# A change to a kernel

A Trainium2 kernel in raw Bass. Each change is traced through the code before it is run; then its result is given, and at the end why.

## The inputs

From the reference program:

~~~python
D_MODEL = 1024
BATCH = 1
SEQ = 1024
DEPTH = 1
MIX_WIDTH = 512
N_BRANCH = 4
MLA_HEADS = 8
QK_NOPE = 64
QK_ROPE = 32
V_HEAD = 64
Q_LORA = 384
KV_LORA = 256
ROPE_THETA = 10000.0
Q_BLOCK = 128
POOL_WINDOWS = (2, 4, 8, 16)
POOL_GROUP = MIX_WIDTH // 4
SSD_HEADS = 8
SSD_HEADDIM = 64
SSD_GROUPS = 2
SSD_STATE = 64
SSD_CHUNK = 128
CONV_WIDTH = 4
SSD_XBC = SSD_HEADS * SSD_HEADDIM + 2 * SSD_GROUPS * SSD_STATE
LRU_BLOCKS = 8
LRU_BLOCK = MIX_WIDTH // LRU_BLOCKS
LRU_C = 8.0
D_FF = 4 * D_MODEL
PLE_DIM = 256
EPS = 1e-6
SPLIT_SIZES = (Q_LORA, KV_LORA, QK_ROPE,
               MIX_WIDTH,
               MIX_WIDTH, SSD_XBC, SSD_HEADS,
               MIX_WIDTH, MIX_WIDTH,
               N_BRANCH * D_MODEL)
IN_COLS = sum(SPLIT_SIZES)
GRID_W = 64
CTX_LEN = 256
CHUNK = 64
GLA_HEADS = 4
GLA_DK = 64
GLA_DV = 128
GLA_GATE_RANK = 16
GLA_GATE_TAU = 16.0
RET_HEADS = 4
RET_DK = 128
RET_DV = 128
RET_GAMMA_EXP0 = 5
ROPE_BASE = 10000.0
N_EXPERTS = 16
EXPERT_FF = 1408
def setup_inputs(seed=0):
    out = dict(first_inputs(seed))
    for name, value in second_inputs(seed + 1).items():
        if name != "x":
            out[name + "_2"] = value
    return out
def setup_inputs(seed=0):
    import zlib
    import numpy as np
    out = dict(_drawn_inputs(seed))
    spreads = {}
    factors = {'q_norm': 8.0,
     'kv_norm': 8.0,
     'ssd_conv_b': 7.222,
     'lru_conv_b': 3.253,
     'lru_b_a': 64.0,
     'lru_b_i': 64.0,
     'g_ple': 7.845,
     'norm1_w_2': 4.745,
     'gla_gate_b_2': 5.283,
     'gla_norm_w_2': 8.0,
     'ret_norm_w_2': 8.0,
     'norm2_w_2': 6.914}
    for name, (base, spread) in spreads.items():
        noise = np.random.default_rng([zlib.crc32(name.encode()), seed]).standard_normal(out[name].shape)
        drawn = base * np.exp(spread * noise) if base else spread * noise
        out[name] = jnp.asarray(drawn.astype(out[name].dtype))
    for name, factor in factors.items():
        out[name] = (out[name] * factor).astype(out[name].dtype)
    return out
~~~

## The kernel

This version passes the check below. Parts that the changes do not touch are left out, as marked.

~~~python
from contextlib import ExitStack
import numpy as np
import concourse.bass as bass
from concourse import mybir
F32 = mybir.dt.float32
F32R = mybir.dt.float32r
I32 = mybir.dt.int32
U32 = mybir.dt.uint32
ALU = mybir.AluOpType
AF = mybir.ActivationFunctionType
AX = mybir.AxisListType
EPS = 1e-6
T = 1024
S = 1280
# ... lines 15 to 20 left out
def offsets(table):
    out, at = {}, 0
# ... lines 23 to 31 left out
        self.at, self.holder, self.strict = {}, {}, False
# ... lines 33 to 36 left out
    def bank(self, b, *event):
        was = self.holder.get(b, ("none",))
        self.holder[b] = event
        return self(*was)
# ... lines 41 to 43 left out
    def up(self, *event):
        self.n += self.by
        if event:
            self.count.at[event] = (self.sem, self.n)
        return self.sem, self.by
# ... lines 49 to 55 left out
    def wait_ge(self, sem, value):
        return self
    def then_inc(self, sem, by):
        return self
# ... lines 60 to 67 left out
        self.gen, self.at, self.u = gen, at, 0
    def fill(self, n, *point, least=0):
        for _ in range(n):
# ... lines 71 to 73 left out
        self.at[point] = self.u
# ... lines 75 to 77 left out
        self.at[point] = 10 ** 6
# ... lines 79 to 81 left out
        self.at[point] = self.u
class Follow:
    def __init__(self, gen, at):
        self.gen, self.at, self.u = gen, at, 0
# ... lines 86 to 90 left out
def program(nc, I, out):
    ctx = ExitStack()
    on = Count()
# ... lines 94 to 97 left out
    def dma_sem(name):
        return sem("dma_" + name, 16)
    base = {}
    def sb(name, n, dt=F32, c=ctx, p=128):
        base[name] = nc.sbuf_base
        return c.enter_context(nc.sbuf_tensor(name, [p, n], dt))[:, :]
    def scratch(name, shape):
        return nc.dram_tensor(name, shape, F32, kind="Internal").ap()
    D_u = scratch("D_u", [22, 128, T])
    D_g = scratch("D_g", [32, 128, T])
    D_y = scratch("D_y", [16, 128, T])
    D_dt = scratch("D_dt", [8, T])
    D_xb = scratch("D_xb", [8, 128, T])
    D_v = scratch("D_v", [29, 128, 1280])
    D_o = scratch("D_o", [8, 128, T])
# ... lines 113 to 118 stand in the diff
    warm = sb("warm", 1)
    bank = [ctx.enter_context(nc.psum_tensor(f"bank{i}", [128, 512], F32))[:, :] for i in range(8)]
    def pr(name, i=0, n=1):
        return par[:, PO[name][0] + i:PO[name][0] + i + n]
    def cn(name, a=0, b=None):
        o, n = CO[name]
        src, o = (con, o) if o < NCON1 else (con2[0], o - NCON1)
        return src[:, o + a:o + (n if b is None else b)]
    ident, ones = cn("ident"), cn("ones")
    def half(h):
        return slice(h * 512, h * 512 + 512)
# ... lines 130 to 134 left out
    WH, WL = sb("WH", 2048, F32R), sb("WL", 2048, F32R)
    WR = sb("WR", 3 * 1024)
    stg = sb("stg", 2048)
    res = sb("res", 8 * T)
    aq2 = sb("aq2", 2 * T)
    acq, ac2 = aq2[:, 0:T], aq2[:, T:2 * T]
    md = sb("md", 96)
    mod = md.rearrange("p (m s) -> p m s", s=2)
    cs_ = sb("cs_", 24)
    cf = sb("cf", 16)
    sb("XH_pad", 8, c=c1)
    XH, XL = sb("XH", 8 * T, F32R, c1), sb("XL", 8 * T, F32R, c1)
    first = on.first = sem("first").sem
    def xc(j):
        return res[:, j * T:(j + 1) * T]
    def xs(size, hi=None, lo=None, off=0):
        hi, lo = (XH, XL) if hi is None else (hi, lo)
# ... lines 152 to 165 stand in the diff
    def w_load(e, n):
        if n >= NT:
            return
        src, K = tiles[n]
        if n >= 3:
            e.wait_ge(*on("w_lo", n - 3))
        e.dma_start(WR[:, n % 3 * 1024:n % 3 * 1024 + K * 128], src).then_inc(*w_raw[n % 3].up("w_raw", n))
    def w_split_hi(e, n):
        if n >= NT:
            return
        m = tiles[n][1] * 128
        raw, hi = WR[:, n % 3 * 1024:n % 3 * 1024 + m], WH[:, n % 2 * 1024:n % 2 * 1024 + m]
        if n >= 2:
            e.wait_ge(*on("w_used", n - 2))
        e.wait_ge(*on("w_raw", n))
        e.activation(hi, raw, AF.Copy).then_inc(*w_hi.up("w_hi", n))
    def w_split_lo(e, n):
        if n >= NT:
            return
        m = tiles[n][1] * 128
        raw, hi = WR[:, n % 3 * 1024:n % 3 * 1024 + m], WH[:, n % 2 * 1024:n % 2 * 1024 + m]
        e.wait_ge(*on("w_hi", n))
        e.tensor_tensor(WL[:, n % 2 * 1024:n % 2 * 1024 + m], raw, hi.bitcast(F32), ALU.subtract).then_inc(
            *w_lo.up("w_lo", n))
    def gemm_steps(e, n, x, a, b, bk, last, at_k=None):
        K, j = tiles[n][1], n % 2 * 1024
        e.wait_ge(*on("w_lo", n))
        for k in range(K):
            whi, wlo = (w[:, j + k * 128:j + k * 128 + 128] for w in (WH, WL))
            xhi, xlo = x(k, a, b)
# ... lines 196 to 205 left out
    def gemm(*args):
        for _ in gemm_steps(*args):
            pass
# ... lines 209 to 235 left out
    sq = sb("sq", 2 * T, c=c0)
# ... lines 237 to 518 left out
        e.activation(cosT, tB, AF.Sin, scale=0.5).then_inc(*mla_act.up("mla.trig"))
# ... lines 520 to 596 left out
        V = mla_dve
# ... lines 598 to 664 left out
        for _ in steps:
            pass
    def attention_scale_dve(e, i, u):
        V = mla_dve
# ... lines 669 to 685 left out
        V = mla_dve
# ... lines 687 to 703 left out
        e.activation(t1, t1, AF.Exp, scale=-1.0).then_inc(*A.up(*key, "exp"))
# ... lines 705 to 729 left out
        for _ in log1p_steps(*args):
# ... lines 731 to 891 left out
        V = ssd_dve
# ... lines 893 to 907 left out
        A = ssd_act
# ... lines 909 to 962 left out
        V = ssd_dve
# ... lines 964 to 1032 left out
        V = ssd_dve
# ... lines 1034 to 1101 left out
        A = lru_act
# ... lines 1103 to 1132 left out
        V = lru_dve
# ... lines 1134 to 1213 left out
    def pool_act(e, st):
        for g in range(4):
            st.upto("pool", g)
            for k in range(2):
# ... lines 1218 to 1220 left out
                e.activation(tj(yo, g % 2)[:, half(k)], bank[B_S[g % 2][k]][:, :], AF.Copy,
                             scale=pr("pool_scale", g)).then_inc(*pl_act.up("pl.y", g, k))
    def pool_dve(e, st):
        V = pl_dve
# ... lines 1225 to 1247 left out
    YH, YL = sb("YH", 8 * T, F32R, c2), sb("YL", 8 * T, F32R, c2)
# ... lines 1249 to 1254 left out
    br_act, br_dve, br_pool = sem("act_branch"), sem("dve_branch"), sem("pool_branch")
    ff_pe, ff_act, ff_dve, ff_pool = sem("pe_ff"), sem("act_ff"), sem("dve_ff"), sem("pool_ff")
    pl2_act, pl2_dve, pl2_pool = sem("act_ple"), sem("dve_ple"), sem("pool_ple")
    d_gate = [dma_sem(f"gate{i}") for i in range(3)]
    d_yin = [dma_sem(f"y_in{i}") for i in range(4)]
# ... lines 1260 to 1265 stand in the diff
        return stg[:, i % 2 * 512:i % 2 * 512 + 512]
    rN = stg[:, T:2 * T]
# ... lines 1268 to 1278 left out
    def branch_sp(e):
# ... lines 1280 to 1294 left out
        for m in range(8):
            for h in range(2):
# ... lines 1297 to 1303 stand in the diff
            e.wait_ge(*on("br.ylo", n - 4))
        e.dma_start(tj(yr, n % 4), D_y[n]).then_inc(*d_yin[n % 4].up("br.y", n))
    def branch_pe(e):
        for n in range(32):
            b, m = divmod(n, 8)
            off = b % 2 * 4 * T
            for h in range(2):
                bk = (2 * n + h) % 8
                e.wait_ge(*on.bank(bk, "br.ev", n, h))
                gemm(e, 60 + n, xs(T, off=off), h * 512, h * 512 + 512, bk, h == 1,
                     (lambda k: e.wait_ge(*on("br.ylo", 4 * b + k))) if m + h == 0 else None)
        for m in range(8):
            for h in range(2):
                bk = (2 * m + h) % 8
                e.wait_ge(*on.bank(bk, "wo.ev", m, h))
                gemm(e, N_OUT + m, xs(T), h * 512, h * 512 + 512, bk, h == 1,
                     (lambda k: e.wait_ge(*on("wo.lo", h, k))) if m == 0 else None)
    def branch_y_act(e, b, j):
# ... lines 1322 to 1326 left out
        e.activation(XH[:, o:o + T], tj(yr, n % 4), AF.Copy).then_inc(*br_act.up("br.yhi", n))
    def branch_act(e):
# ... lines 1329 to 1332 left out
        for n in range(32):
            b, m = divmod(n, 8)
            w_split_hi(e, 62 + n)
# ... lines 1336 to 1338 left out
        for h in range(2):
            for j in range(8):
                o = j * T + h * 512
                e.wait_ge(*on("br.acc", 24 + j, h))
                e.wait_ge(*on("w_used", 91))
# ... lines 1344 to 1353 stand in the diff
        e.activation(YH[:, o:o + 512], xc(m)[:, half(h)], AF.Copy, scale=pr(gain, m)).then_inc(*A.up(nxt + ".hi", h, m))
    def next_lo(e, V, nxt, gain, m, h):
        o = m * T + h * 512
        e.wait_ge(*on(nxt + ".hi", h, m))
        e.scalar_tensor_tensor(YL[:, o:o + 512], xc(m)[:, half(h)], pr(gain, m), YH[:, o:o + 512].bitcast(F32),
                               ALU.mult, ALU.subtract).then_inc(*V.up(nxt + ".lo", h, m))
    def sum_sq_act(e, A, key, m, h):
        q = 2 * m + h
        e.wait_ge(*on(key + ".res", m, h))
        if m:
            if q >= 6:
                e.wait_ge(*on(key + ".q_free", q - 4))
            e.activation(q_slot(q), xc(m)[:, half(h)], AF.Square).then_inc(*A.up(key + ".sq", m, h))
        else:
            e.activation(acq[:, half(h)], xc(m)[:, half(h)], AF.Square).then_inc(*A.up(key + ".sq", m, h))
    def branch_dve(e):
        V = br_dve
# ... lines 1371 to 1380 left out
        for n in range(32):
# ... lines 1382 to 1386 left out
            for h in range(2):
                bk = (2 * n + h) % 8
# ... lines 1389 to 1397 left out
        def low(h, j):
            if j % 2 == 0:
                o = j * T + h * 512
                e.wait_ge(*on("wo.hi", h, j))
                e.tensor_tensor(XL[:, o:o + 512], mrg[:, o:o + 512], XH[:, o:o + 512].bitcast(F32),
                                ALU.subtract).then_inc(*V.up("wo.lo", h, j))
# ... lines 1404 to 1406 left out
        for m in range(8):
            for h in range(2):
                e.wait_ge(*on("gemm", N_OUT + m, h * 512))
                e.wait_ge(*on("wo.x", m, h))
                e.scalar_tensor_tensor(xc(m)[:, half(h)], bank[(2 * m + h) % 8][:, :], 0.5, ac2[:, half(h)],
                                       ALU.mult, ALU.add).then_inc(*V.up("wo.ev", m, h))
                on.at["wo.res", m, h] = on.at["wo.ev", m, h]
# ... lines 1414 to 1420 stand in the diff
        if 2 <= q < 16:
            e.wait_ge(*on(key + ".sq", q // 2, q % 2))
            a = acq[:, half(q % 2)]
            e.tensor_tensor(a, a, q_slot(q), ALU.add).then_inc(*V.up(key + ".q_free", q))
            on.at[key + ".sum",] = on.at[key + ".q_free", q]
    def branch_pool(e):
        for n in range(32):
            w_split_lo(e, 62 + n)
        for h in range(2):
            for j in range(1, 8, 2):
                o = j * T + h * 512
                e.wait_ge(*on("wo.hi", h, j))
# ... lines 1433 to 1466 stand in the diff
                        e.wait_ge(*on("ada.diag", i))
                        e.wait_ge(*on.bank(4 + 2 * i + h, "ada.ev", 47, i))
                        for k in range(4):
                            o = (4 * h + k) * 128
# ... lines 1471 to 1563 stand in the diff
        e.dma_start(pT, I["pT"]).then_inc(*d_p.up("pT"))
        for t in range(16):
            w_load(e, N_PLE + t + 3)
    def ple_pe(e):
        for m in range(8):
            for two in range(2):
                if two and m == 0:
                    e.wait_ge(*on("ple.plo", 3))
                for h in range(2):
                    bk = (4 * m + 2 * two + h) % 8
                    e.wait_ge(*on.bank(bk, "ple.ev", m, two, h))
                    gemm(e, N_PLE + 2 * m + two, xs(T, PH, PL) if two else xs(T, YH, YL), h * 512, h * 512 + 512, bk,
                         h == 1, (lambda k: e.wait_ge(*on("ple.lo", h, k))) if m == 0 and not two else None)
# ... lines 1577 to 1579 left out
        A = pl2_act
# ... lines 1581 to 1606 left out
    def ple_dve(e):
        V = pl2_dve
# ... lines 1609 to 1618 left out
        for m in range(8):
# ... lines 1620 to 1627 left out
            for h in range(2):
                q, rs = q_slot(h), xc(m)[:, half(h)]
# ... lines 1630 to 1634 left out
                e.scalar_tensor_tensor(rs, q, 0.5, rs, ALU.mult, ALU.add).then_inc(*V.up("ple.res", m, h))
# ... lines 1636 to 1638 left out
    def ple_pool(e):
        for t in range(16):
            w_split_lo(e, N_PLE + t + 2)
# ... lines 1642 to 1644 left out
    XH2, XL2 = sb("XH2", 8 * S, F32R, cX), sb("XL2", 8 * S, F32R, cX)
    hb_, cx = sb("hb_", 2 * T, c=c2), sb("cx", 8 * 256, c=c2)
    rc_, rr_, gc = sb("rc_", 768, c=c2), sb("rr_", T, c=c2), sb("gc", 8, c=c2)
# ... lines 1648 to 1655 stand in the diff
    IN2_UNITS = [(n, k) for n in range(29) for k in range(len(SEG[n]))]
    IN2_UNITS[:4] = [(0, 0), (1, 0), (0, 1), (1, 1)]
    def in2_bank(n, s):
        return s % 2 + 2 * (n == 1)
    def upto_v(*ms):
        return sum(len(s) for s in SEG[:1 + max(1, *(order2.index(m) for m in ms))])
    def in2_pe(e):
        for u, (n, s) in enumerate(IN2_UNITS):
# ... lines 1664 to 1737 left out
    CX_SQ = {3: (ac2[:, 0:512], 0, 512), 5: (ac2[:, 512:1024], 512, 1024), 7: (rc_[:, 0:512], 1024, 1536),
             9: (rc_[:, 512:768], 1536, 1792), 11: (stg2[:, 1024:1280], 1792, 2048)}
    def fin_act(e, st):
        A = f_act
# ... lines 1742 to 1754 left out
        for i in range(16):
# ... lines 1756 to 1760 left out
            if i in CX_SQ:
                e.wait_ge(*on("cx"))
                to, a, b = CX_SQ[i]
# ... lines 1764 to 1777 left out
    def fin_dve(e, st):
        V = f_dve
# ... lines 1780 to 1816 left out
        for j in range(8):
# ... lines 1818 to 1822 left out
            e.tensor_scalar(cj, cj, mod[:, j, 1:2], None, ALU.add).then_inc(*V.up("cx.x", j))
            e.wait_ge(*on("cx.hi", j))
            e.tensor_tensor(XL2[:, j * S + T:j * S + S], cj, XH2[:, j * S + T:j * S + S].bitcast(F32),
                            ALU.subtract).then_inc(*V.up("cx.lo", j))
        for j in range(8):
            st.upto("xb", j)
            e.scalar_tensor_tensor(xc(j), xc(j), pr("g_final", j), acq, ALU.mult, ALU.mult).then_inc(*V.up("xb", j))
# ... lines 1830 to 1836 left out
    gz = [gke[:, 0:T], gST[:, 256:1280]]
    c.close()
# ... lines 1839 to 1845 stand in the diff
    RD = [(rc, d) for rc in range(2) for d in range(2)]
    def vtile(e, m):
# ... lines 1848 to 1851 left out
    def gla_sp(e, st):
# ... lines 1853 to 1855 left out
        e.dma_start(ggw[0:32, :], I["gla_gw"]).then_inc(*d_gla[0].up("gla.w"))
# ... lines 1857 to 1925 left out
    def gla_pe_(e, st):
        P = gla_pe
        for rc in range(2):
# ... lines 1929 to 1942 left out
            for d in range(2):
# ... lines 1944 to 1977 left out
                for k in range(2):
                    for a in range(2):
                        e.wait_ge(*on.bank(B_S[0][a], "gla.ST", rc, d, a, k))
                    for cc in range(4 * k, 4 * k + 4):
                        for a in range(2):
                            rs = slice(a * 64, a * 64 + 64)
# ... lines 1984 to 1989 left out
                for k in range(2):
# ... lines 1991 to 1994 left out
                    for cc in range(4 * k, 4 * k + 4):
# ... lines 1996 to 2000 left out
                        for a in range(2):
                            rs = slice(a * 64, a * 64 + 64)
# ... lines 2003 to 2012 left out
        A = gla_act
# ... lines 2014 to 2082 left out
    def gla_dve_(e, st):
        V = gla_dve
        join(e, "fin")
        for rc in range(2):
# ... lines 2087 to 2092 left out
            for d in range(2):
# ... lines 2094 to 2103 left out
                for cc in range(10):
                    lo, hi = cc * 128, cc * 128 + 128
# ... lines 2106 to 2205 left out
    for i in range(2):
        k0, v0 = 20480 + i * S, 25856 + i * S
        rmem.append(dict(q=res[:, (2 + i) * T:(3 + i) * T], qs=res[:, (4 + i) * T:(5 + i) * T], k=RM[:, k0:k0 + S],
                         v=RM[:, v0:v0 + S], ks=stg[:, T:2 * T] if i else RM[:, 23040:24064],
                         g=res[:, (6 + i) * T:(7 + i) * T], o=(acq, ac2)[i],
                         keN=[rm(S) for d in range(2)], vN=rm(S), qe=[rm(T) for d in range(2)],
# ... lines 2212 to 2218 stand in the diff
        M, D = rmem[i], d_ret[i]
        for x in names:
            tile_ = {"q": 21, "qs": 21, "k": 13, "ks": 13, "v": 17, "g": 25}[x] + h
            vtile(e, tile_)
            if x in ("qs", "ks"):
# ... lines 2224 to 2228 left out
    def ret_first_sp(e, part):
        if part == 0:
            e.wait_ge(*on("gla.ov", 1, 1, 1, 1))
            e.dma_start(rC, I["rope2"][0]).then_inc(*d_rope.up())
            e.dma_start(rS, I["rope2"][1]).then_inc(*d_rope.up("ret.rope"))
# ... lines 2234 to 2319 left out
        for n0, n in G8:
# ... lines 2321 to 2348 left out
        A = ret_act
# ... lines 2350 to 2433 left out
        V, M = ret_dve, rmem[h % 2]
# ... lines 2435 to 2443 left out
        V = ret_dve
# ... lines 2445 to 2520 left out
        V, Ss = ret_dve, rmem[h % 2]["Ss"]
# ... lines 2522 to 2524 left out
        for n0, n in G8:
# ... lines 2526 to 2543 left out
        V, M = ret_dve, rmem[h % 2]
# ... lines 2545 to 2653 left out
        A = o2_act
# ... lines 2655 to 2672 left out
        e.activation(rs8, rs8, AF.Exp, scale=-0.5).then_inc(*A.up("out2.r8"))
# ... lines 2674 to 2691 left out
        V = o2_dve
# ... lines 2693 to 2846 left out
        lo = EL[n % NR]
# ... lines 2848 to 2860 left out
        lo = EL[n % NR]
# ... lines 2862 to 2909 left out
        A = x_act
# ... lines 2911 to 2964 left out
        V = x_dve
# ... lines 2966 to 3094 left out
        for _ in inproj_pool(e):
# ... lines 3096 to 3099 left out
        for _ in in2_pool(e):
# ... lines 3101 to 3128 left out
    on.holder = {}
    on.strict = True
    block = ctx.enter_context(nc.Block())
    @block.tensor
    def _(e):
        pe_program(e)
    @block.scalar
    def _(e):
        act_program(e)
    @block.vector
    def _(e):
        dve_program(e)
    @block.gpsimd
    def _(e):
        pool_program(e)
    @block.sync
    def _(e):
# ... lines 3146 to 3150 left out
def layout(x, **A):
    L = {}
# ... lines 3153 to 3175 left out
    L["w_ukv"] = np.concatenate([kn, vv], 1)
    wl = np.zeros((2, 4, 128, 128), f)
    for s, n in enumerate(("lru_w_a", "lru_w_i")):
        for b in range(8):
            o = (b % 2) * 64
            wl[s, b // 2, o:o + 64, o:o + 64] = A[n][0, b]
    L["w_lru"] = np.ascontiguousarray(wl.reshape(8, 128, 128).transpose(1, 0, 2)).reshape(128, 1024)
# ... lines 3183 to 3189 stand in the diff
    L["w_ada"] = np.ascontiguousarray(A["w_ada_2"][0].T.reshape(48, 128, 1024))
    L["fnorm"] = np.ascontiguousarray(A["final_norm_w_2"][None])
    L["ctxT"] = np.ascontiguousarray(A["ctx_2"][0].T.reshape(8, 128, 256).transpose(1, 0, 2)).reshape(128, 2048)
    w2 = A["w_in_2"][0]
    L["w_in2"] = tile(np.concatenate([w2[:, 1024:1056], np.zeros((1024, 96), f), w2[:, 256:512], w2[:, 512:1024],
# ... lines 3195 to 3207 left out
    def cut(w, widths, K):
        w = w.reshape(16, K, 128, -1)
        out, at = [], 0
# ... lines 3211 to 3278 left out
def kernel(**inputs):
# ... lines 3280 to 3283 left out
    L = layout(**{k: _np.asarray(v) for k, v in inputs.items()})
    nc = _bacc.Bacc("TRN2", target_bir_lowering=False, num_devices=1)
    arrays, I = {}, {}
    for name, a in L.items():
        a = _np.ascontiguousarray(a)
        arrays[f"in_{name}_dram"] = a
        I[name] = nc.dram_tensor(f"in_{name}_dram", a.shape, _mybir.dt.from_np(a.dtype), kind="ExternalInput").ap()
# ... lines 3291 to 3294 left out
~~~

## The check

Each version is built for the chip and then run in the instruction-level simulator with its race detector on. The run must end, and the outputs must be finite and agree with the reference within bounds. A version can fail by a data race, a semaphore race, a deadlock, NaN or inf, wrong values, a read of memory that it has not written, or a refusal by the build. The simulator fills memory that was never written with NaN and refuses most reads of bytes that still belong to an earlier tile.

## Change 1, to the kernel above

~~~diff
--- before.py
+++ after.py
@@ -113,6 +113,7 @@
     D_h = scratch("D_h", [T, 1024])
     D_m5 = scratch("D_m5", [1, 1024])
     D_acc = scratch("D_acc", [T, 1024])
+    D_f = scratch("D_f", [32, 128, T])
     par = sb("par", NPAR)
     con = sb("con", NCON1)
     con2 = [None]
@@ -152,14 +153,12 @@
         return lambda k, a, b: (hi[:, off + k * size + a:off + k * size + b], lo[:, off + k * size + a:off + k * size + b])
     tiles = [(I["w_in"][m], 8) for m in range(60)]
     tiles += [(I["w_branch"][m], 4) for m in range(32)] + [(I["w_out"][m], 8) for m in range(8)]
-    for f in range(9):
-        tiles += [(I["w_ff1"][4 * f + j], 8) for j in range(4)] if f < 8 else []
-        tiles += [(I["w_ff2"][8 * (f - 1) + m], 4) for m in range(8)] if f else []
+    tiles += [(I["w_ff2"][t], 8) for t in range(32)]
     tiles += [x_ for m in range(8) for x_ in ((I["w_ple_gate"][m], 8), (I["w_ple"][m], 2))]
     order2 = [7, 9, 10, 11, 1, 3, 4, 0, 8, 2, 5, 6, 12, 13, 14, 17, 18, 21, 22, 15, 16, 19, 20, 23, 24, *range(25, 29)]
     N_IN2 = len(tiles)
     tiles += [(I["w_in2"][m], 8) for m in order2] + [(I["w_out2"][m], 8) for m in range(8)]
-    N_OUT, N_FF, N_PLE, N_OUT2 = 92, 100, 196, N_IN2 + 29
+    N_OUT, N_FF, N_PLE, N_OUT2 = 92, 100, 132, N_IN2 + 29
     NT = len(tiles)
     w_raw = [dma_sem(f"w_raw{i}") for i in range(3)]
     w_hi, w_lo, w_used = sem("w_hi"), sem("w_lo"), sem("w_used")
@@ -1260,6 +1259,10 @@
     d_xin = [dma_sem(f"x_in{i}") for i in range(2)]
     d_ada = [dma_sem(f"ada{i}") for i in range(2)]
     d_p = dma_sem("p_in")
+    d_v = [dma_sem(f"v_out{i}") for i in range(2)]
+    d_xb = [dma_sem(f"xb_out{i}") for i in range(4)]
+    d_o = [dma_sem(f"o_out{i}") for i in range(4)]
+    d_ret = [{x: dma_sem(f"ret{i}{x}") for x in ("q", "qs", "k", "ks", "v", "g")} for i in range(2)]
     def q_slot(i):
         return stg[:, i % 4 * 512:i % 4 * 512 + 512]
     def f_slot(i):
@@ -1297,7 +1300,10 @@
                 if m:
                     e.wait_ge(*on("wo.ev", m - 1, h))
                 e.dma_start(ac2[:, half(h)], I["xT"][m][:, half(h)]).then_inc(*d_xin[h].up("wo.x", m, h))
-            w_load(e, N_OUT + m + 3)
+            if m < 5:
+                w_load(e, N_OUT + m + 3)
+            if m == 6:
+                up_load(e, 0)
     def branch_y_sp(e, b, j):
         n = 4 * b + j
         if n >= 4:
@@ -1344,10 +1350,16 @@
                 e.activation(XH[:, o:o + 512], mrg[:, o:o + 512], AF.Copy).then_inc(*br_act.up("wo.hi", h, j))
         e.wait_ge(*on("wo.lo", 1, 7))
         for m in range(8):
-            w_split_hi(e, N_OUT + m + 2)
+            if m < 6:
+                w_split_hi(e, N_OUT + m + 2)
             for h in range(2):
-                next_hi(e, br_act, "wo", "ff", "g_mlp", m, h)
+                block_hi(e, m, h)
                 sum_sq_act(e, br_act, "wo", m, h)
+                if m >= 4 and h == 1:
+                    factor_hi(e, 2, m - 4)
+                if m == 7 and h == 0:
+                    up_hi(e, 0, 0)
+                    up_hi(e, 0, 1)
     def next_hi(e, A, key, nxt, gain, m, h):
         o = m * T + h * 512
         e.wait_ge(*on(key + ".res", m, h))
@@ -1414,7 +1426,12 @@
                 sum_sq_dve(e, V, "wo", m, h)
                 if m + h == 0:
                     e.wait_ge(*on("wo.lo", 1, 7))
-                next_lo(e, V, "ff", "g_mlp", m, h)
+                block_lo(e, m, h)
+                if m >= 4 and h == 1:
+                    factor_sum(e, 2, m - 4)
+                if m == 7 and h == 0:
+                    up_sum(e, 0, 0)
+                    up_sum(e, 0, 1)
         sum_sq_dve(e, V, "wo", 8, 0)
     def sum_sq_dve(e, V, key, m, h, lag=1):
         q = 2 * m + h - lag
@@ -1433,34 +1450,218 @@
                 e.tensor_tensor(XL[:, o:o + 512], mrg[:, o:o + 512], XH[:, o:o + 512].bitcast(F32),
                                 ALU.subtract).then_inc(*br_pool.up("wo.lo", h, j))
         for m in range(8):
-            w_split_lo(e, N_OUT + m + 2)
+            if m < 6:
+                w_split_lo(e, N_OUT + m + 2)
+            if m >= 4:
+                if m == 7:
+                    up_lo(e, 0, 0)
+                    up_lo(e, 0, 1)
+                factor_lo(e, br_pool, 2, m - 4)
     def norm_pe(e, key):
         e.wait_ge(*on(key[0] + ".sum"))
         rstd_pe(e, acq, T, (6, 7), (key[1],))
-    FF = []
-    for f in range(9):
-        FF += [(f, 0, j) for j in range(4)] if f < 8 else []
-        FF += [(f - 1, 1, m) for m in range(8)] if f else []
     NORM_FF, NORM_PLE = ("wo", "ff"), ("ff", "ple")
+    def up_bank(n, i):
+        return (7 * n + i) % 8
+    def placed(name, addr, n, dt=F32):
+        return nc.alloc_sbuf_tensor_at(name, [128, n], dt, offset=addr)[:, :]
+    def addr(name):
+        return -(-base[name] // 32) * 32
+    xa, ya = addr("XH"), addr("YH")
+    FACTOR_AT = (ya + 8192, ya, ya + 16384, xa, xa + 16384, xa + 32768, xa + 49152)
+    FH = [placed(f"FH{i}", a_, 2048, F32R) for i, a_ in enumerate(FACTOR_AT)]
+    FACTOR_LOW = [a_ + (32768 if i < 3 else 8192) for i, a_ in enumerate(FACTOR_AT)]
+    FL = [placed(f"FL{i}", a_, 2048, F32R) for i, a_ in enumerate(FACTOR_LOW)]
+    FS = [placed(f"FS{i}", a_, 2048) for i, a_ in enumerate(FACTOR_LOW)]
+    y11, y22 = placed("y11", ya + 24576, 2048), placed("y22", ya + 57344, 2048)
+    def quarter(a, k):
+        return a[:, k * 512:k * 512 + 512]
+    k2 = quarter(y11, 3)
+    h_slots = [quarter(y11, 0), quarter(y11, 1), quarter(y11, 2), *(quarter(y22, k) for k in range(4))]
+    h_last = [quarter(placed("h_last", xa, 2048), k) for k in range(4)]
+    kept = (quarter(stg, 0), quarter(stg, 1), k2)
+    a21, a22, a11, a12 = (quarter(WR, k) for k in range(4))
+    WRr, WLf, aqr = (placed("WRr", addr("WR") + 8192, 1024, F32R), placed("WLf", addr("WL"), 2048),
+                     placed("aqr", addr("aq2"), 2048, F32R))
+    UH = [quarter(WH, 0), quarter(WH, 1), quarter(WH, 2), quarter(WH, 3), quarter(WRr, 0), quarter(aqr, 2), quarter(aqr, 0)]
+    UL = [quarter(WL, 0), quarter(WL, 1), quarter(WL, 2), quarter(WL, 3), quarter(WRr, 1), quarter(aqr, 3), quarter(aqr, 1)]
+    US = [quarter(WLf, 0), quarter(WLf, 1), quarter(WLf, 2), a11, a22, quarter(aq2, 3), quarter(aq2, 1)]
+    UP_SUM = {0: (a11, a12, ALU.add), 1: (a21, a22, ALU.add), 2: (a11, a22, ALU.add), 5: (a21, a11, ALU.subtract),
+              6: (a12, a22, ALU.subtract)}
+    d_up, d_fin = d_v, d_o + d_xb
+    d_fs_ = [*d_ret[0].values(), *d_ret[1].values()][:11]
+    def rN_(h):
+        return rN[:, half(h)]
+    UP_OUT = ((0, 1), (1, 0), (1, 1), (0, 0))
+    def up_slot(n, b):
+        return (h_last[b], 7 + b) if n == 15 else (h_slots[(4 * n + b) % 7], (4 * n + b) % 7)
+    def up_slot_free(e, n, b):
+        if n < 15 and 4 * n + b >= 7:
+            n0, b0 = divmod(4 * n + b - 7, 4)
+            e.wait_ge(*on("h.out", 2 * n0 + UP_OUT[b0][0], UP_OUT[b0][1]))
+        if n == 15:
+            e.wait_ge(*on("up.mm", 15, 3))
+    def up_load(e, n):
+        for t in range(2):
+            if n == 0:
+                e.wait_ge(*on("w_lo", (97, 99)[t]))
+            else:
+                e.wait_ge(*on("up.sum", n - 1, 6))
+                e.wait_ge(*on("up.lo", n - 1, 3 + t))
+            e.dma_start(WR[:, (1 - t) * 1024:(2 - t) * 1024], I["w_ff1"][2 * n + t]).then_inc(*d_up[t].up("up.raw", n, t))
+    def up_unit_free(e, n, i):
+        if n:
+            e.wait_ge(*on("up.mm", n - 1, i))
+        else:
+            e.wait_ge(*(on("w_used", 98), on("w_used", 98), on("w_used", 99), on("w_used", 99), on("w_lo", 98),
+                        on("wo.ev", 7, 1), on("ff", "sum", 1))[i])
+    def up_sum(e, n, i):
+        p, q, op = UP_SUM[i]
+        for t in range(2):
+            e.wait_ge(*on("up.raw", n, t))
+        up_unit_free(e, n, i)
+        e.tensor_tensor(US[i], p, q, op).then_inc(*ff_dve.up("up.sum", n, i))
+    def up_hi(e, n, i):
+        if i in UP_SUM:
+            e.wait_ge(*on("up.sum", n, i))
+        else:
+            e.wait_ge(*on("up.raw", n, i - 3))
+            up_unit_free(e, n, i)
+        e.activation(UH[i], US[i], AF.Copy).then_inc(*ff_act.up("up.hi", n, i))
+    def up_lo(e, n, i):
+        e.wait_ge(*on("up.hi", n, i))
+        e.tensor_tensor(UL[i], US[i], UH[i].bitcast(F32), ALU.subtract).then_inc(*ff_pool.up("up.lo", n, i))
+    def block_of(m, h):
+        return (1, m, y11) if m < 4 and h == 0 else (0, m - 4, y22) if m >= 4 and h == 1 else None
+    def block_hi(e, m, h):
+        if block_of(m, h):
+            i, k, raw = block_of(m, h)
+            e.wait_ge(*on("wo.res", m, h))
+            e.activation(quarter(raw, k), xc(m)[:, half(h)], AF.Copy, scale=pr("g_mlp", m)).then_inc(
+                *br_act.up("ff.y", i, k))
+            e.activation(quarter(FH[i], k), xc(m)[:, half(h)], AF.Copy, scale=pr("g_mlp", m)).then_inc(
+                *br_act.up("ff.phi", i, k))
+    def block_lo(e, m, h):
+        if block_of(m, h):
+            i, k, _ = block_of(m, h)
+            e.wait_ge(*on("ff.phi", i, k))
+            e.scalar_tensor_tensor(quarter(FL[i], k), xc(m)[:, half(h)], pr("g_mlp", m), quarter(FH[i], k).bitcast(F32),
+                                   ALU.mult, ALU.subtract).then_inc(*br_dve.up("ff.plo", i, k))
+    def factor_sum(e, i, k):
+        to = quarter(FS[i], k)
+        if i == 2:
+            e.wait_ge(*on("ff.y", 1, k))
+            e.wait_ge(*on("ff.y", 0, k))
+            e.tensor_tensor(to, quarter(y11, k), quarter(y22, k), ALU.add).then_inc(*br_dve.up("ff.psum", i, k))
+            return
+        m, h, raw, op = {3: (k, 1, y22, ALU.subtract), 4: (k + 4, 0, y11, ALU.subtract), 5: (k, 1, y11, ALU.add),
+                         6: (k + 4, 0, y22, ALU.add)}[i]
+        e.wait_ge(*on("w_used", 99))
+        e.scalar_tensor_tensor(to, xc(m)[:, half(h)], pr("g_mlp", m), quarter(raw, k), ALU.mult, op).then_inc(
+            *ff_dve.up("ff.psum", i, k))
+    def factor_hi(e, i, k):
+        e.wait_ge(*on("ff.psum", i, k))
+        e.activation(quarter(FH[i], k), quarter(FS[i], k), AF.Copy).then_inc(*(br_act if i == 2 else ff_act).up("ff.phi", i, k))
+    def factor_lo(e, s, i, k):
+        e.wait_ge(*on("ff.phi", i, k))
+        e.tensor_tensor(quarter(FL[i], k), quarter(FS[i], k), quarter(FH[i], k).bitcast(F32), ALU.subtract).then_inc(
+            *s.up("ff.plo", i, k))
+    DH, DL = (YH, XH), (YL, XL)
+    DS = (placed("YLf", addr("YL"), 8 * T), placed("XLf", addr("XL"), 8 * T))
+    def down_load(e, j):
+        q, k = divmod(j, 8)
+        if q == 0:
+            if k < 6:
+                e.wait_ge(*on("up.mm", 15, (1, 0, 2)[k // 2]))
+            else:
+                for b in range(8):
+                    n0, b0 = divmod(52 + b, 4)
+                    e.wait_ge(*on("h.out", 2 * n0 + UP_OUT[b0][0], UP_OUT[b0][1]))
+                e.wait_ge(*on("up.free", 15, 3))
+        elif q == 1:
+            e.wait_ge(*on("up.mm", 15, 6))
+            for o in UP_OUT:
+                e.wait_ge(*on("h.out", 30 + o[0], o[1]))
+        else:
+            e.wait_ge(*on("w_used", N_FF + 8 * q - 9))
+        for h in range(2):
+            e.wait_ge(*on("h.out", j, h))
+        e.dma_start(DS[q % 2][:, k * T:(k + 1) * T], D_f[j]).then_inc(*d_fin[k].up("h.in", j))
+    def down_hi(e, j):
+        q, k = divmod(j, 8)
+        e.wait_ge(*on("h.in", j))
+        e.activation(DH[q % 2][:, k * T:(k + 1) * T], DS[q % 2][:, k * T:(k + 1) * T], AF.Copy).then_inc(
+            *ff_act.up("ff.fhi", j))
+    def down_lo(e, j):
+        q, k = divmod(j, 8)
+        e.wait_ge(*on("ff.fhi", j))
+        e.tensor_tensor(DL[q % 2][:, k * T:(k + 1) * T], DS[q % 2][:, k * T:(k + 1) * T],
+                        DH[q % 2][:, k * T:(k + 1) * T].bitcast(F32), ALU.subtract).then_inc(*ff_dve.up("ff.flo", j))
     def ada_of(t):
-        m = (t + 1) - (t + 1) // 3 - 1
-        return m if (t + 1) % 3 and m < 48 else None
+        return range((t - 2) * 48 // 30, (t - 1) * 48 // 30) if t >= 2 else range(0)
+    def up_store(e, n, b):
+        t, h = UP_OUT[b]
+        to, i = up_slot(n, b)
+        e.wait_ge(*on("up.sq", n, b))
+        e.dma_start(D_f[2 * n + t][:, half(h)], to).then_inc(*d_fs_[i].up("h.out", 2 * n + t, h))
     def ff_sp(e):
+        for n in range(16):
+            if n < 15:
+                up_load(e, n + 1)
+            if n:
+                up_store(e, n - 1, 3)
+            if n < 15:
+                for b in range(3):
+                    up_store(e, n, b)
+        for t in (0, 2):
+            e.wait_ge(*on("up.sum", 15, 6))
+            for i in (3, 4):
+                e.wait_ge(*on("up.lo", 15, i))
+            w_load(e, N_FF + t)
+        for k in (2, 3, 0, 1, 4, 5):
+            down_load(e, k)
+        up_store(e, 15, 0)
+        for k in (6, 7):
+            down_load(e, k)
+        e.wait_ge(*on("up.mm", 15, 4))
+        w_load(e, N_FF + 1)
+        for b in range(1, 4):
+            up_store(e, 15, b)
         for i in range(2):
             e.wait_ge(*on("ada.bc", 1, 1))
             ada_load(e, 0, i)
-        for t in range(96):
-            m = ada_of(t)
-            if m is not None and m + 1 < 48:
-                for i in range(2):
-                    ada_load(e, m + 1, i)
+        for t in range(32):
+            q, m = divmod(t, 8)
+            for a in ada_of(t):
+                if a + 1 < 48:
+                    for i in range(2):
+                        ada_load(e, a + 1, i)
             w_load(e, N_FF + t + 3)
+            if q < 3:
+                down_load(e, 8 * q + 8 + m)
     def ada_load(e, m, i):
         if m:
             e.wait_ge(*on("ada.ev", m - 1, i))
         e.dma_start((ac2, acq)[i], I["w_ada"][m]).then_inc(*d_ada[i].up("ada", m, i))
     def ff_pe_(e):
-        for t, (f, two, m) in enumerate(FF):
+        for n in range(16):
+            for i in range(7):
+                bk = up_bank(n, i)
+                e.wait_ge(*on.bank(bk, "up.kept" if i < 3 else "up.free", n, i))
+                e.wait_ge(*on("up.lo", n, i))
+                for k in range(4):
+                    if n == 0:
+                        e.wait_ge(*on("ff.plo", i, k))
+                    whi, wlo = (w[i][:, k * 128:k * 128 + 128] for w in (UH, UL))
+                    xhi, xlo = quarter(FH[i], k), quarter(FL[i], k)
+                    e.matmul(bank[bk][:, :], whi, xhi, start=k == 0, stop=False)
+                    e.matmul(bank[bk][:, :], whi, xlo, start=False, stop=False)
+                    mm = e.matmul(bank[bk][:, :], wlo, xhi, start=False, stop=k == 3)
+                mm.then_inc(*ff_pe.up("up.mm", n, i))
+                if n + i == 0:
+                    norm_pe(e, NORM_FF)
+        for t in range(32):
+            q, m = divmod(t, 8)
             if t == 1:
                 for i in range(2):
                     for h in range(2):
@@ -1471,93 +1672,202 @@
                             mm = e.matmul(bank[4 + 2 * i + h][:, k * 128:k * 128 + 128], ones, (ac2, acq)[i][:, o:o + 128],
                                           start=True, stop=True)
                         mm.then_inc(*ff_pe.up("ada.bc", i, h))
-            x = xs(T, XH, XL, f % 2 * 4 * T) if two else xs(T, YH, YL)
-            if two and m == 0:
-                e.wait_ge(*on("ff.flo", f * 8 + 7))
             for h in range(2):
                 bk = (2 * t + h) % 4
                 e.wait_ge(*on.bank(bk, "ff.ev", t, h))
-                gemm(e, N_FF + t, x, h * 512, h * 512 + 512, bk, h == 1,
-                     (lambda k: e.wait_ge(*on("ff.lo", h, k))) if t == 0 else None)
-                if t + h == 0:
-                    norm_pe(e, NORM_FF)
+                gemm(e, N_FF + t, xs(T, DH[q % 2], DL[q % 2]), h * 512, h * 512 + 512, bk, h == 1,
+                     (lambda k: e.wait_ge(*on("ff.flo", 8 * q + k))) if m == 0 else None)
+    def up_keep(e, n, j):
+        if n == 0:
+            e.wait_ge(*(on("ff.psum", 5, 3) if j == 2 else on("wo.sum")))
+        else:
+            e.wait_ge(*on("up.free", n - 1, (6, 4, 3)[j]))
+        e.wait_ge(*on("up.mm", n, j))
+        e.activation(kept[j], bank[up_bank(n, j)][:, :], AF.Copy).then_inc(*ff_act.up("up.kept", n, j))
+    def up_square(e, n, b):
+        to, _ = up_slot(n, b)
+        e.wait_ge(*on("up.ev", n, b))
+        e.activation(to, to, AF.Square).then_inc(*ff_act.up("up.sq", n, b))
     def ff_act_(e):
         A = ff_act
+        for i in (2, 3, 4):
+            up_hi(e, 0, i)
+        for k in range(4):
+            factor_hi(e, 3, k)
+        up_keep(e, 0, 0)
+        for k in range(4):
+            factor_hi(e, 4, k)
+        up_keep(e, 0, 1)
         rstd_act(e, rN, 1024, T, (6, 7), ("ff",))
-        def hi(i):
-            f, j, h = i // 8, i % 8 // 2, i % 2
-            o = f % 2 * 4 * T + j * T + h * 512
-            e.wait_ge(*on("ff.sq", i))
-            if f >= 2 and i % 8 == 0:
-                e.wait_ge(*on("w_used", N_FF + FF.index((f - 2, 1, 7))))
-            e.activation(XH[:, o:o + 512], f_slot(i), AF.Copy).then_inc(*A.up("ff.fhi", i))
-        for t, (f, two, m) in enumerate(FF):
-            for h in range(2):
-                if not two:
-                    i = f * 8 + 2 * m + h
-                    e.wait_ge(*on("ff.ev", t, h))
-                    e.activation(f_slot(i), f_slot(i), AF.Square).then_inc(*A.up("ff.sq", i))
-                    hi(i)
-                elif f == 7:
+        up_hi(e, 0, 5)
+        for k in range(4):
+            factor_hi(e, 5, k)
+        up_hi(e, 0, 6)
+        for k in range(4):
+            factor_hi(e, 6, k)
+        for n in range(16):
+            if n:
+                up_keep(e, n, 0)
+                up_keep(e, n, 1)
+            up_keep(e, n, 2)
+            if n < 15:
+                for i in (0, 1, 2, 3):
+                    up_hi(e, n + 1, i)
+                up_square(e, n, 0)
+                up_hi(e, n + 1, 4)
+                up_square(e, n, 1)
+                up_hi(e, n + 1, 5)
+                up_square(e, n, 2)
+                up_square(e, n, 3)
+                up_hi(e, n + 1, 6)
+        e.wait_ge(*on("up.mm", 15, 1))
+        w_split_hi(e, N_FF)
+        for k in (2, 3, 0, 1):
+            down_hi(e, k)
+        up_square(e, 15, 0)
+        for k in (4, 5):
+            down_hi(e, k)
+        up_square(e, 15, 1)
+        for k in (6, 7):
+            down_hi(e, k)
+        up_square(e, 15, 2)
+        up_square(e, 15, 3)
+        e.wait_ge(*on("up.mm", 15, 3))
+        w_split_hi(e, N_FF + 1)
+        for t in range(32):
+            q, m = divmod(t, 8)
+            w_split_hi(e, N_FF + t + 2)
+            if q < 3:
+                down_hi(e, 8 * q + 8 + m)
+            else:
+                for h in range(2):
+                    if t == 24 and h == 0:
+                        e.wait_ge(*on("w_used", N_FF + 23))
                     next_hi(e, A, "ff", "ple", "g_ple", m, h)
                     sum_sq_act(e, A, "ff", m, h)
-            w_split_hi(e, N_FF + t + 2)
+    def up_first_dve(e):
+        V = ff_dve
+        up_sum(e, 0, 2)
+        for k in range(4):
+            factor_sum(e, 3, k)
+            if k:
+                factor_lo(e, V, 3, k - 1)
+        factor_sum(e, 4, 0)
+        factor_lo(e, V, 3, 3)
+        for k in range(1, 4):
+            factor_sum(e, 4, k)
+        up_sum(e, 0, 5)
+        for k in range(4):
+            factor_sum(e, 5, k)
+            if k:
+                factor_lo(e, V, 5, k - 1)
+        factor_sum(e, 6, 0)
+        factor_lo(e, V, 5, 3)
+        for k in range(1, 4):
+            factor_sum(e, 6, k)
+        up_sum(e, 0, 6)
     def ff_dve_(e):
         V = ff_dve
-        def lo(i):
-            f, j, h = i // 8, i % 8 // 2, i % 2
-            o = f % 2 * 4 * T + j * T + h * 512
-            e.wait_ge(*on("ff.fhi", i))
-            e.tensor_tensor(XL[:, o:o + 512], f_slot(i), XH[:, o:o + 512].bitcast(F32), ALU.subtract).then_inc(
-                *V.up("ff.flo", i))
-        for t, (f, two, m) in enumerate(FF):
-            if t == 0:
-                e.wait_ge(*on("a0.cv"))
-                e.wait_ge(*on("ff", "sum", 1))
-                for i in range(2):
-                    for k in range(8):
-                        e.tensor_scalar((ac2, acq)[i][:, k * 128:k * 128 + 128], ident, cf[:, 2 * k + i:2 * k + i + 1], None,
-                                        ALU.mult).then_inc(*V.up("ada.diag", i))
-            a = ada_of(t)
-            if a is not None:
-                for i in range(2):
-                    raw, to = (ac2, acq)[i], mod[:, a, i:i + 1]
-                    e.wait_ge(*on("ada", a, i))
-                    for h in range(2):
-                        e.wait_ge(*on("ada.bc", i, h))
-                        if h:
-                            e.wait_ge(*V.now)
-                        e.tensor_tensor_reduce(raw[:, half(h)], raw[:, half(h)], bank[4 + 2 * i + h][:, :], 1.0,
-                                               to if h else pr("b_ada", a), ALU.mult, ALU.add, to).then_inc(
-                            *V.up("ada.ev", a, i))
+        up_first_dve(e)
+        for n in range(16):
+            p3, p4, p5, p6 = (bank[up_bank(n, i)][:, :] for i in range(3, 7))
+            k0, k1, k2 = kept
+            def out_(b, p, k, free):
+                to = up_slot(n, b)[0]
+                e.wait_ge(*V.now)
+                e.tensor_tensor(to, p, k, ALU.add).then_inc(*V.up(*free))
+                e.wait_ge(*V.now)
+                e.scalar_tensor_tensor(to, to, 0.0, rN_(UP_OUT[b][1]), ALU.max, ALU.mult).then_inc(*V.up("up.ev", n, b))
+            if n < 15:
+                for i in (0, 1, 2):
+                    up_sum(e, n + 1, i)
+            else:
+                for k in (2, 3, 0, 1):
+                    down_lo(e, k)
+            for j in range(3):
+                e.wait_ge(*on("up.kept", n, j))
+            e.wait_ge(*on("up.mm", n, 3))
+            e.wait_ge(*on("ff", "rstd", 1))
+            up_slot_free(e, n, 0)
+            out_(0, p3, k0, ())
+            e.tensor_tensor(k0, k2, k0, ALU.subtract).then_inc(*V.up())
+            e.tensor_tensor(k2, k2, k1, ALU.subtract).then_inc(*V.up())
+            e.wait_ge(*V.now)
+            c22 = up_slot(n, 2)[0]
+            up_slot_free(e, n, 2)
+            e.tensor_tensor(c22, p3, k2, ALU.add).then_inc(*V.up("up.free", n, 3))
+            if n == 15:
+                for k in (4, 5):
+                    down_lo(e, k)
+            e.wait_ge(*on("up.mm", n, 4))
+            up_slot_free(e, n, 1)
+            out_(1, p4, k1, ())
+            e.tensor_tensor(k0, p4, k0, ALU.add).then_inc(*V.up("up.free", n, 4))
+            if n == 15:
+                for k in (6, 7):
+                    down_lo(e, k)
+            e.wait_ge(*on("up.mm", n, 5))
+            out_(2, p5, c22, ("up.free", n, 5))
+            if n < 15:
+                up_sum(e, n + 1, 5)
+            e.wait_ge(*on("up.mm", n, 6))
+            up_slot_free(e, n, 3)
+            out_(3, p6, k0, ("up.free", n, 6))
+            if n < 15:
+                up_sum(e, n + 1, 6)
+        e.wait_ge(*on("a0.cv"))
+        for i in range(2):
+            for k in range(8):
+                e.tensor_scalar((ac2, acq)[i][:, k * 128:k * 128 + 128], ident, cf[:, 2 * k + i:2 * k + i + 1], None,
+                                ALU.mult).then_inc(*V.up("ada.diag", i))
+        for t in range(32):
+            q, m = divmod(t, 8)
+            a = list(ada_of(t))
             for h in range(2):
-                if not two:
-                    i = f * 8 + 2 * m + h
-                    e.wait_ge(*on("gemm", N_FF + t, h * 512))
-                    e.wait_ge(*on("ff", "rstd", h))
-                    if i >= 2:
-                        e.wait_ge(*on("ff.flo", i - 2))
-                    e.scalar_tensor_tensor(f_slot(i), bank[(2 * t + h) % 4][:, :], 0.0, rN[:, half(h)], ALU.max,
-                                           ALU.mult).then_inc(*V.up("ff.ev", t, h))
-                    if i % 8:
-                        lo(i - 1)
-                    if i % 8 == 7:
-                        lo(i)
-                else:
-                    rs = xc(m)[:, half(h)]
-                    e.wait_ge(*on("gemm", N_FF + t, h * 512))
-                    e.tensor_tensor(rs, rs, bank[(2 * t + h) % 4][:, :], ALU.add).then_inc(*V.up("ff.ev", t, h))
-                    if f == 7:
-                        on.at["ff.res", m, h] = V.now
-                        sum_sq_dve(e, V, "ff", m, h)
-                        next_lo(e, V, "ple", "g_ple", m, h)
+                if h < len(a):
+                    ada_dve(e, a[h])
+                rs = xc(m)[:, half(h)]
+                e.wait_ge(*on("gemm", N_FF + t, h * 512))
+                e.tensor_tensor(rs, rs, bank[(2 * t + h) % 4][:, :], ALU.add).then_inc(*V.up("ff.ev", t, h))
+                if q == 3:
+                    on.at["ff.res", m, h] = V.now
+                    sum_sq_dve(e, V, "ff", m, h)
+                    next_lo(e, V, "ple", "g_ple", m, h)
+            if q < 3:
+                down_lo(e, 8 * q + 8 + m)
         sum_sq_dve(e, V, "ff", 8, 0)
         e.wait_ge(*V.now)
         for q in range(2):
             e.scalar_tensor_tensor(cs_[:, q * 8:q * 8 + 8], mod[:, 8:16, q], 1.0, pr("norm1", 0, 8), ALU.add,
                                    ALU.mult).then_inc(*V.up("cs"))
+    def ada_dve(e, a):
+        V = ff_dve
+        for i in range(2):
+            raw, to = (ac2, acq)[i], mod[:, a, i:i + 1]
+            e.wait_ge(*on("ada", a, i))
+            for h in range(2):
+                e.wait_ge(*on("ada.bc", i, h))
+                if h:
+                    e.wait_ge(*V.now)
+                e.tensor_tensor_reduce(raw[:, half(h)], raw[:, half(h)], bank[4 + 2 * i + h][:, :], 1.0,
+                                       to if h else pr("b_ada", a), ALU.mult, ALU.add, to).then_inc(
+                    *V.up("ada.ev", a, i))
     def ff_pool_(e):
-        for t in range(96):
+        up_lo(e, 0, 2)
+        up_lo(e, 0, 3)
+        for k in range(4):
+            factor_lo(e, ff_pool, 4, k)
+        up_lo(e, 0, 4)
+        up_lo(e, 0, 5)
+        for k in range(4):
+            factor_lo(e, ff_pool, 6, k)
+        up_lo(e, 0, 6)
+        for n in range(1, 16):
+            for i in range(7):
+                up_lo(e, n, i)
+        w_split_lo(e, N_FF)
+        w_split_lo(e, N_FF + 1)
+        for t in range(32):
             w_split_lo(e, N_FF + t + 2)
     def ple_sp(e):
         join(e, "ff")
@@ -1648,8 +1958,6 @@
     c2.close()
     f_pe, f_act, f_dve = sem("pe_fin"), sem("act_fin"), sem("dve_fin")
     d_con2, d_cx = dma_sem("con2"), dma_sem("cx")
-    d_v = [dma_sem(f"v_out{i}") for i in range(2)]
-    d_xb = [dma_sem(f"xb_out{i}") for i in range(4)]
     in2_at = {}
     i2_act, i2_dve = sem("act_in2"), sem("dve_in2")
     SEG = [[(0, 512), (512, 1024)] + ([(1024, 1280)] if m < 7 or 13 <= m < 21 else []) for m in order2]
@@ -1839,7 +2147,6 @@
     go2, ggw, gsm = aq2, stg[:, 0:512], stg[:, 512:560]
     gla_pe, gla_act, gla_dve = sem("pe_gla"), sem("act_gla"), sem("dve_gla")
     d_gla = [dma_sem(f"gla{i}") for i in range(5)] + d_x[0:1]
-    d_o = [dma_sem(f"o_out{i}") for i in range(4)]
     G10 = ((0, 4), (4, 4), (8, 2))
     G9 = ((0, 4), (4, 4), (8, 1))
     ORDERS = ([8, 9] + list(range(7)), [9, 8] + list(range(7, 0, -1)))
@@ -2212,7 +2519,6 @@
                          Ss=[rm(T) for d in range(2)], ST=rm(T), Dm=rm(640)))
     ret_pe, ret_act, ret_dve, ret_pool = sem("pe_ret"), sem("act_ret"), sem("dve_ret"), sem("pool_ret")
     d_rope = dma_sem("ret_rope")
-    d_ret = [{x: dma_sem(f"ret{i}{x}") for x in ("q", "qs", "k", "ks", "v", "g")} for i in range(2)]
     G8 = ((0, 4), (4, 4))
     def ret_load_sp(e, h, *names):
         i = h % 2
@@ -3183,7 +3489,7 @@
     L["w_branch"] = np.concatenate([tile(A["w_branch"][0, b]) for b in range(4)])
     L["w_out"] = tile(A["w_out"][0])
     L["w_ff1"] = tile(A["w_ff1"][0])
-    L["w_ff2"] = np.concatenate([tile(A["w_ff2"][0, q * 512:(q + 1) * 512]) for q in range(8)])
+    L["w_ff2"] = np.concatenate([tile(A["w_ff2"][0, q * 1024:(q + 1) * 1024]) for q in range(4)])
     L["w_ple_gate"] = tile(A["w_ple_gate"][0])
     L["w_ple"] = tile(A["w_ple"][0])
     L["pT"] = np.ascontiguousarray(A["p"][0, 0].T.reshape(2, 128, 1024).transpose(1, 0, 2)).reshape(128, 2048)
~~~

### Trace

1. Hunks in order.
- DRAM scratch `D_f` [32,128,T] is added.
- `tiles`: w_ff1 leaves the stream and w_ff2 becomes 32 tiles of K=8. N_PLE becomes 132.
- DMA semaphore lists `d_v`, `d_xb`, `d_o`, `d_ret` are created earlier.
- `branch_sp`, `branch_act`, `branch_dve`, `branch_pool`: the last loads and splits are cut, and blocks, factor 2 and units 0 and 1 of the up projection are started.
- New placed tensors FH/FL/FS, y11/y22, WRr, WLf, aqr, and UH/UL/US over WR, WH, WL, aq2, XH/XL, YH/YL.
- `ada_of` has a new body. `ff_sp`, `ff_pe_`, `ff_act_`, `ff_dve_`, `ff_pool_` are rewritten: 16 rounds of 7 products, then 32 down tiles.
- Old semaphore definitions are deleted, and the w_ff2 layout is cut by 1024.

2. Tile numbers: 60+32+8 = 100 = N_FF, and 100+32 = 132 = N_PLE. The layout gives 4 groups of 8 tiles with K=8, matching `q, m = divmod(t, 8)`. These agree.

3. Algebra. WR quarters 2,3 hold tile 2n (a11, a12), and quarters 0,1 hold tile 2n+1 (a21, a22). Products: 0 (a11+a12)·y22, 1 (a21+a22)·y11, 2 (a11+a22)(y11+y22), 3 a11(y12−y22), 4 a22(y21−y11), 5 (a21−a11)(y11+y12), 6 (a12−a22)(y21+y22). Outputs: p3+k0 is C12, p4+k1 is C21, p5+p3+k2−k1 is C22, and p6+p4+k2−k0 is C11. `UP_OUT` names (0,1),(1,0),(1,1),(0,0). This is Strassen's scheme with the right signs.

4. Is any factor buffer overlapped? From ya: FH1 0, FH0 8192, FH2 16384, y11 24576, FL1 32768, FL0 40960, FL2 49152, y22 57344; each is 8192 bytes and the total is 65536. From xa: FH3/FL3 at 0/8192, FH4/FL4 at 16384/24576, FH5/FL5 at 32768/40960, FH6/FL6 at 49152/57344. They are disjoint. Sums 3 to 6 wait `w_used` 99, so the output projection has finished with XH/XL. The Y side follows `wo.lo` 1,7.

5. Weight handover at n=0. Tile 98 is WR slot 2 and WH slot 0; tile 99 is WR slot 0 and WH slot 1; tile 97 is WR slot 1. `up_load(0)` waits `w_lo` 97 for cols 1024:2048 and 99 for 0:1024. Units 0,1 wait `w_used` 98, units 2,3 wait 99, and unit 4 (WR cols 2048 on) waits `w_lo` 98. Unit 5 over ac2 waits `wo.ev` 7,1, and unit 6 over acq waits `("ff","sum",1)`. Each matches its bytes.

6. Does the start deadlock? SP at m=6 waits `w_lo` 99, which Pool produces at m=5 after `factor_lo(2,0)`. That needs only DVE and ACT work of m=4. DVE's `up_sum(0,0)` at m=7 needs `up.raw`, already issued. No cycle appears.

7. Banks: `up_bank` = (7n+i)%8. Round 14 starts at bank 2 and round 15 at bank 1, which product (13,6) held. Product (15,1) takes bank 2 after kept (14,0), and (15,3) takes bank 4 after kept (14,2). Bank i=3 is freed on c22, its second read, and i=4 on the k0 update, also its second. Each wait covers every reader.

8. Output slots: round 2, b=0 has 4n+b = 8, so it waits the store of index 1, (0,1), in slot 1. That matches. Round 15 uses `h_last` over FH3 after `up.mm` 15,3, with semaphores 7 to 10; the list has 11. SP issues stores (n−1,3) and (n,0..2) after `up_load(n+1)`, whose waits are met by round n−1 work. This runs without a cycle.

9. Down input: k=0,1 lie over FL1 and wait product 1; k=2,3 wait product 0; k=4,5 wait product 2; k=6,7 wait the eight stores and `up.free` 15,3 for k2. For q=1, `up.mm` 15,6 and the last four stores are awaited. For q=2, `w_used` 107 is the last tile of q=0. These loads are ordered, and each has its own semaphore per k.

10. The ada stream. `ada_of(t)` is `range((t - 2) * 48 // 30, (t - 1) * 48 // 30)`. t=2 gives 0; t=3 gives 1,2; t=24 gives 35; t=25 gives 36,37; t=31 gives 46,47. `ada_load` writes `(ac2, acq)[i]`, so acq takes a DMA for every tile up to 47, and `ada_dve` multiplies in place in `raw` = acq up to t=31. Who else touches acq in that span?

11. At q=3 (t=24 to 31) ACT calls `sum_sq_act(e, A, "ff", m, h)`. For m=0 it runs `e.activation(acq[:, half(h)], xc(m)[:, half(h)], AF.Square)`, and for q≥2 DVE's `sum_sq_dve` does acq = acq + slot. `acq` is aq2[:, 0:T], the same bytes as the ada buffer i=1. In the old schedule ada tile 47 fell at t=70 and this sum began at t=88, so the two uses were apart.

12. Does any wait separate them now? The Square at t=24 waits only `ff.res` (0,h), plus `w_used` N_FF+23 for YH. SP's `ada_load(e, 36, 1)` waits `ada.ev` 35,1, which DVE posts before `ff.ev` (24,0), and then fills all 1024 columns of acq. Nothing makes that DMA wait for the Square, nor the Square for `ada` 36. The Trainium skill's overview says engines run independently and synchronise only through semaphores, so unsynchronised access is a real hazard.

13. The next trips do not mend it. At t=25 `ada_dve(36)` overwrites acq with the product, then the sum for (1,0) adds into it on DVE, while ada loads through 47 replace the contents again. The norm sum would be wrong too, but the unordered DMA write against the ACT write comes first.

14. Ranking: the up phase and the down input hold up under the traced trips. The acq collision between the ada DMA and the Square at down tile 24 is unordered on every schedule, and wrong numbers follow from it. A race detector should report the unordered pair before any output comparison. The forecast is a data race on acq.

Verdict before the run: it fails with a data race (chance of passing: 4 in 100).

### Result

The version failed with a data race.

~~~text
RaceCondition: Single-core race (core 0)
WRITE(aq2) without proper synchronization with prior op WRITE(aq2) that updates dma_ada1 to 592, but this WRITE only waited on dma_ada1 >= 576. The prior op is SDMA packets on HWDGE queue of SP (qSPDynamicHW) engines 0,1,2,3,4,5,6,7,8,9,10,11,12,13,14,15 (#516 on engine 0).
Prior Instruction I-32925 :  SP DMACopy wait:S[dve_ff]>=536 out=[dt.float32@aq2_set:[[2048, 128], [1, 1024]]] in=[dt.float32@in_w_ada_dram_set+4718592:[[1024, 128], [1, 1024]]] queue=qSPDynamicHW mode=Copy oob_is_err=True cce_op=AluOpType.bypass single_packet=False ant_dge_precooked=True  update:S[dma_ada1]+=16
Current Instruction I-22193 : ACT Activation wait:S[dve_ff]>=537 out=[dt.float32@aq2_set:[[2048, 128], [1, 512]]] in=[dt.float32@res_set:[[8192, 128], [1, 512]], 0, 1, 0] func=ActivationFunctionType.Square  update:S[act_ff]++1
~~~

## Trying a fix

Steps 11 and 12 found this. I-32925 is the SP `ada_load` into acq, raising dma_ada1 to 592, tile 36; I-22193 is the ACT Square into `aq2`, ordered only after 576, tile 35. A repair must finish all 48 tiles before down tile 24; moving only the sum would need spare space.

~~~diff
--- before.py
+++ after.py
@@ -1599,5 +1599,5 @@
                         DH[q % 2][:, k * T:(k + 1) * T].bitcast(F32), ALU.subtract).then_inc(*ff_dve.up("ff.flo", j))
     def ada_of(t):
-        return range((t - 2) * 48 // 30, (t - 1) * 48 // 30) if t >= 2 else range(0)
+        return range((t - 2) * 48 // 22, (t - 1) * 48 // 22) if 2 <= t < 24 else range(0)
     def up_store(e, n, b):
         t, h = UP_OUT[b]
@@ -1825,6 +1825,6 @@
             a = list(ada_of(t))
             for h in range(2):
-                if h < len(a):
-                    ada_dve(e, a[h])
+                for c in a[2 * h:2 * h + 2]:
+                    ada_dve(e, c)
                 rs = xc(m)[:, half(h)]
                 e.wait_ge(*on("gemm", N_FF + t, h * 512))
~~~

Down tiles 2 to 23 now carry ada tiles 0 to 47, two or three each, and the slices take them in order. DVE finishes tile 47 before `ff.ev` (24,0), on which the Square waits, so acq and ac2 are free. SP still waits only for `ada.ev` posted within the same tile, so no cycle is added. The main risk is a second fault in left-out per-layer-embedding lines that this race hid. Chance of passing: 82 in 100.

The patched version passed the check.

The pass confirms that no ada load is now unordered with the norm sum in `acq`. The patch cures the fault; the patched version was not run on a chip. It gives up the overlap of the ada stream with down tiles 24 to 31. "must finish all 48 tiles before down tile 24" is too strong: a tile 47 finished in tile 24 before `ff.ev` 24,0 would do too.

## Why change 1 failed

The message itself shows the deciding rule: a write is ordered after a DMA if its waits, direct or through another engine, cover that DMA's full increment, and here they reach only 576 of `dma_ada1`, not 592. Here the Square's wait on DVE's count covers only the ada loads that DVE had waited for by then.

Before the change, the ada stream ended at t=70 and the sum began at t=88, so that same wait on `ff.res` covered every load.

The results on a chip would be at risk too. The Trainium skill's overview says engines synchronise only through semaphores. Even in a lucky order, `ada_dve` and the later loads overwrite the norm sum.

The trace in hindsight. The verdict before the run was right. Steps 10 to 12 decided it, and their figures recount, as do the old ones in step 11 (t=70 and t=88).

In step 12, "waits only `ff.res`" leaves out what ACT passed earlier at t=24 in `w_split_hi`: `w_used` 124 and `w_raw` 126. Neither orders the ada load. In step 13 the addition for (1,0) comes at h=1, after `ada_dve` of 37 as well as 36.

The ruined norm sum of step 13 is gone from the patched version too, since `ada_dve` of 47 comes before the first Square. The patch leaves the up phase and the down input of steps 3 to 9 as they were, and they passed with it.

To carry over. When a change shortens the stream that a side job is spread over, recompute the job's last load and last use, and compare them with the next user of its buffers and the waits between.
